# A change to a kernel

A Trainium2 kernel in raw Bass. Each change is traced through the code before it is run; then its result is given, and at the end why.

## The inputs

From the reference program:

~~~python
D_MODEL = 1024
BATCH = 1
SEQ = 256
DEPTH = 2
GRID_W = 64
CTX_LEN = 256
HEAD_DIM = 64
A_HEADS = 6
A_KV_HEADS = 2
A_GROUP = A_HEADS // A_KV_HEADS
WINDOW = 128
B_HEADS = 4
B_NOPE = 64
B_ROPE = 32
B_V = 64
B_Q_LORA = 256
B_KV_LORA = 128
C_HEADS = 6
C_KV_HEADS = 2
C_GROUP = C_HEADS // C_KV_HEADS
Q_BLOCK = 128
N_EXPERTS = 16
EXPERT_FF = 1024
CAPACITY_FACTOR = 2
N_BRANCHES = 3
ROPE_THETA = 10000.0
LN_EPS = 1e-5
RMS_EPS = 1e-6
ALPHA = (2 * DEPTH) ** 0.25
BETA = (8 * DEPTH) ** -0.25
A_SCALE = HEAD_DIM ** -0.5
B_SCALE = (B_NOPE + B_ROPE) ** -0.5
C_SCALE = HEAD_DIM ** -0.5
A_Q_W = A_HEADS * HEAD_DIM
A_KV_W = A_KV_HEADS * HEAD_DIM
C_Q_W = C_HEADS * HEAD_DIM
C_KV_W = C_KV_HEADS * HEAD_DIM
B_O_W = B_HEADS * B_V
IN_SIZES = (A_Q_W, A_KV_W, A_KV_W, B_Q_LORA, B_KV_LORA, B_ROPE, C_Q_W, C_KV_W, C_KV_W, N_BRANCHES * D_MODEL)
IN_W = sum(IN_SIZES)
BRANCH_W = A_Q_W + B_O_W + C_Q_W
kernel_name = "hybrid_diffusion_prefix_trunk"
def setup_inputs(seed: int = 0) -> dict:
    key = jax.random.key(seed)
    ks = jax.random.split(key, 24)
    nrm = lambda k, shape, scale: jax.random.normal(k, shape, jnp.float32) * scale
    gain = lambda k, shape: 1.0 + 0.02 * jax.random.normal(k, shape, jnp.float32)
    L = DEPTH
    return {
        "x": nrm(ks[0], (BATCH, SEQ, D_MODEL), 1.0),
        "c": nrm(ks[1], (BATCH, D_MODEL), 1.0),
        "ctx": nrm(ks[2], (BATCH, CTX_LEN, D_MODEL), 1.0),
        "c_ctx": nrm(ks[3], (D_MODEL,), 1.0),
        "w_ada": nrm(ks[4], (L, D_MODEL, 6 * D_MODEL), 0.5 * D_MODEL ** -0.5),
        "b_ada": nrm(ks[5], (L, 6 * D_MODEL), 0.01),
        "w_in": nrm(ks[6], (L, D_MODEL, IN_W), D_MODEL ** -0.5),
        "a_sink": nrm(ks[7], (L, A_HEADS), 0.5),
        "b_q_norm": gain(ks[8], (L, B_Q_LORA)),
        "b_kv_norm": gain(ks[9], (L, B_KV_LORA)),
        "b_w_uq": nrm(ks[10], (L, B_Q_LORA, B_HEADS * (B_NOPE + B_ROPE)), B_Q_LORA ** -0.5),
        "b_w_ukv": nrm(ks[11], (L, B_KV_LORA, B_HEADS * (B_NOPE + B_V)), B_KV_LORA ** -0.5),
        "c_q_norm": gain(ks[12], (L, HEAD_DIM)),
        "c_k_norm": gain(ks[13], (L, HEAD_DIM)),
        "w_branch": nrm(ks[14], (L, BRANCH_W, D_MODEL), A_Q_W ** -0.5),
        "w_out": nrm(ks[15], (L, D_MODEL, D_MODEL), BETA * D_MODEL ** -0.5),
        "ln1_g": gain(ks[16], (L, D_MODEL)),
        "ln1_b": nrm(ks[17], (L, D_MODEL), 0.01),
        "w_router": nrm(ks[18], (L, D_MODEL, N_EXPERTS), D_MODEL ** -0.5),
        "w_gate": nrm(ks[19], (L, N_EXPERTS, D_MODEL, EXPERT_FF), D_MODEL ** -0.5),
        "w_up": nrm(ks[20], (L, N_EXPERTS, D_MODEL, EXPERT_FF), D_MODEL ** -0.5),
        "w_down": nrm(ks[21], (L, N_EXPERTS, EXPERT_FF, D_MODEL), BETA * EXPERT_FF ** -0.5),
        "ln2_g": gain(ks[22], (L, D_MODEL)),
        "ln2_b": nrm(ks[23], (L, D_MODEL), 0.01),
    }
def setup_inputs(seed=0):
    import zlib
    import numpy as np
    out = dict(_drawn_inputs(seed))
    spreads = {}
    factors = {'ctx': 6.727,
     'c_ctx': 2.87,
     'b_ada': 8.0,
     'a_sink': 64.0,
     'b_q_norm': 8.0,
     'b_kv_norm': 8.0,
     'b_w_uq': 8.0,
     'b_w_ukv': 3.611,
     'c_q_norm': 8.0,
     'c_k_norm': 8.0,
     'ln1_b': 3.912,
     'ln2_b': 4.062}
    for name, (base, spread) in spreads.items():
        noise = np.random.default_rng([zlib.crc32(name.encode()), seed]).standard_normal(out[name].shape)
        drawn = base * np.exp(spread * noise) if base else spread * noise
        out[name] = __import__('jax').numpy.asarray(drawn.astype(out[name].dtype))
    for name, factor in factors.items():
        out[name] = (out[name] * factor).astype(out[name].dtype)
    return out
~~~

## The kernel

This version passes the check below. Parts that the changes do not touch are left out, as marked.

~~~python
import concourse.bass as bass
# ... lines 2 to 7 stand in the diff
P = 128
D = 1024
KT = D // P
DEPTH = 2
HD = 64
HEADS_A, HEADS_B = 6, 4
QK_B, ROPE_B = 96, 32
EXPERTS, CAP = 16, 32
ALPHA = (2 * DEPTH) ** 0.25
SCALE_AC, SCALE_B = HD ** -0.5, QK_B ** -0.5
LN_EPS, RMS_EPS = 1e-5, 1e-6
RING, SLOT = 8, 2048
ADA_BANK, TURN_BANK = 7, 6
GATE_COL = 1696
CHUNKS = {0: [(0, 512)], 1: [(512, 512)], 2: [(1056, 512)], 3: [(1024, 32), (1568, 128)]}
BRANCH_TILES = [(0, 3), (3, 5), (5, 8)]
SH1, SC1, G1, SH2, SC2, G2 = range(6)
C_ID, C_MASK, C_ROPE, C_IOTA, C_ALL = 0, 128, 640, 1024, 1056
# ... lines 26 to 28 left out
             ("P", 2, 0), ("TA", 3), ("P", 2, 1), ("TC", 0), ("P", 2, 2), ("TC", 1), ("P", 2, 3), ("TC", 2),
             ("TC", 3)]
PAIRS = [("A", 0), ("A", 2), ("A", 4), ("B", 0), ("B", 2), ("C", 0), ("C", 2), ("C", 4)]
def trunk(nc, x, c, ctx_in, c_ctx, w_ada, b_ada, w_in, a_sink, b_q_norm, b_kv_norm, b_w_uq, b_w_ukv, c_q_norm,
          c_k_norm, w_branch, w_out, ln1_g, ln1_b, w_router, w_gate, w_up, w_down, ln2_g, ln2_b, consts, out):
    es = ExitStack()
    with es:
        def sb(name, shape):
# ... lines 37 to 54 stand in the diff
        wr = sb("wr", [P, KT, EXPERTS])
        sink = sb("sink", [P, HEADS_A])
        nsink = sb("nsink", [P, HEADS_A])
        eps = sb("eps", [P, 2])
        krr = sb("krr", [P, 4, ROPE_B])
        small = sb("small", [P, 96])
        stats = sb("stats", [P, 2, 6])
        affn = sb("affn", [P, 2, 32])
        posn = sb("posn", [P, 2, 32])
        max8 = sb("max8", [32, 8])
        psum = es.enter_context(nc.psum_tensor("psum", [P, 8, 512], F32))
        mod_all = nc.dram_tensor("mod_all", (DEPTH, 2, 48, P), F32).ap()
        def part(t, at, *shape):
            n = 1
            for s in shape:
                n *= s
            v = t[:, at:at + n]
            if len(shape) == 2:
                v = v.rearrange("p (a b) -> p a b", b=shape[1])
            if len(shape) == 3:
                v = v.rearrange("p (a b c) -> p a b c", b=shape[1], c=shape[2])
            return v
        ident = cst[:, C_ID:C_ID + P]
        iota1 = cst[:, C_IOTA:C_IOTA + CAP]
        qT = {"A": part(A, 0, 6, 512), "C": part(A, 3072, 6, 512), "B": part(A, 6144, 4, 512)}
        kT = {"A": part(A, 8192, 512), "C": part(A, 8704, 512), "B": part(A, 9216, 4, 512)}
        V = {"A": part(A, 11264, 4, P), "C": part(A, 11776, 4, P), "B": part(A, 12288, 4, 256)}
        merged = part(A, 0, 4, D)
        mT = part(A, 4096, KT, 512)
        xsT = part(A, 0, KT, 1024)
        sil = part(A, 8192, 2, 512)
        hid = part(A, 9216, 2, 512)
        hidT = part(A, 10240, 2, 512)
        ysb = part(A, 11264, 2, 512)
        qpad = part(B, 0, 2, 768)
        knat = part(B, 1536, 2, P)
        cqn = part(B, 1792, 2, 384)
        qbn = part(B, 2560, 2, 384)
        kbn = part(B, 3328, 2, 384)
        oT = part(B, 0, KT, 512)
        YG = part(B, 0, 4, D)
        uq = part(PR, 0, 2, 384)
        ukv = part(PR, 768, 512)
# ... lines 98 to 103 stand in the diff
        m1, m2, sq, xg = (part(W, 512 * i, 512) for i in range(4))
# ... lines 105 to 112 stand in the diff
        topT = part(W, 3072, 4, 256)
        ohw = part(hT[:, :, :].rearrange("p a b -> p (a b)"), 0, 4, 512)
        ohT = part(hT[:, :, :].rearrange("p a b -> p (a b)"), 2048, 8, 256)
        bank_filled = [sem(f"bank_filled{b}") for b in range(8)]
        bank_drained = [sem(f"bank_drained{b}") for b in range(8)]
        slot_filled = [sem(f"slot_filled{s}") for s in range(RING)]
        slot_free = [sem(f"slot_free{s}") for s in range(RING)]
        consts_in = sem("consts_in")
        c_in = sem("c_in")
        zeros_set = sem("zeros_set")
        x_in = sem("x_in")
        proj_par_in = sem("proj_par_in")
        norm_par_in = sem("norm_par_in")
        router_in = sem("router_in")
        sink_in = sem("sink_in")
        bias_in = sem("bias_in")
        mod_stored = sem("mod_stored")
# ... lines 130 to 135 stand in the diff
        cqn_ready = sem("cqn_ready")
        qkb_ready = sem("qkb_ready")
        qk_ready = sem("qk_ready")
        pads_zero = sem("pads_zero")
        max_ready = sem("max_ready")
        prob_ready = sem("prob_ready")
        gate_used = sem("gate_used")
        merged_ready = sem("merged_ready")
# ... lines 144 to 155 left out
        y_used = sem("y_used")
        out_stored = sem("out_stored")
        dve_step = sem("dve_step")
        act_step = sem("act_step")
        pool_step = sem("pool_step")
        block = es.enter_context(nc.Block())
        groups = {}
# ... lines 163 to 169 stand in the diff
            return b
        def drained(eng, key):
            b, _, n = groups[key]
            eng.wait_ge(bank_drained[b], n)
        def second(eng, key):
            b, _, n = groups[key]
            eng.wait_ge(bank_drained[b], n - 1)
            return b
        def streams(l):
            return [0, 1] if l < DEPTH - 1 else [1]
        def tiles(l):
# ... lines 181 to 186 stand in the diff
            return 32 * (2 * l + s) if l == 0 else 64
        ADA_LATER = [(0, 1), (0, 2), (1, 0), (1, 1), (1, 2)]
        QKV_TURNS = 16
        ada_due = {}
        for n in range(8 * len(ADA_LATER)):
            at = n if n < QKV_TURNS else QKV_TURNS + (n - QKV_TURNS) * 11 // 4
            which = ADA_LATER[n // 8]
            ada_due.setdefault(at, {})["products"] = which + (n % 8,)
            if n % 8 == 7:
                ada_due.setdefault(at, {})["move"] = which
                ada_due.setdefault(at + 2, {})["turn"] = which
                if which[1] == 2:
                    ada_due.setdefault(at + 4, {})["rows"] = which[0]
        @block.tensor
        def _(pe):
            def begin(key, takers=1, bank=None):
                b = turn[0] % 6 if bank is None else bank
                if bank is None:
                    turn[0] += 1
                if drains[b]:
                    pe.wait_ge(bank_drained[b], drains[b])
                fills[b] += 1
                drains[b] += takers
                groups[key] = (b, fills[b], drains[b])
                return b
            def end(ins, b):
# ... lines 213 to 224 stand in the diff
                    ins.then_inc(slot_free[n % RING], 1)
                    event = (slot_free[n % RING], frees[n % RING])
                freed[n] = event
            def mm(o, a, b, start=True, stop=True):
                return nc.tensor.matmul(o, a, b, start=start, stop=stop, skip_group_check=True)
            def ada_products(l, third, k):
                if k == 0:
                    begin(("ada", l, third), bank=ADA_BANK)
                n, w = piece(w_ada[l, k * P:(k + 1) * P, third * 2048:(third + 1) * 2048], 2048)
                for g in range(4):
                    ins = mm(psum[32 * g:32 * g + 32, ADA_BANK, :], cs[:, k, :], w[:, 512 * g:512 * g + 512],
                             k == 0, k == KT - 1)
                if k == KT - 1:
                    free(n, event=end(ins, ADA_BANK))
                else:
                    free(n, ins)
            def ada_turn(l, third):
                drained(pe, ("ada", l, third))
                b = begin(("adaT", l, third), bank=TURN_BANK)
                for j in range(4):
                    ins = nc.tensor.transpose(psum[:, b, P * j:P * j + P], modrow[:, P * j:P * j + P], ident)
                end(ins, b)
            def ada_rows(l):
                pe.wait_ge(mod_cols, 3 * l + 3)
                b = begin(("adaR", l), bank=TURN_BANK)
                end(nc.tensor.transpose(psum[0:96, b, 0:P], modcol[:, l, :, :].rearrange("p s c -> p (s c)"), ident), b)
# ... lines 251 to 266 left out
            def qkv(l):
                held, turns = None, 0
                for step in QKV_STEPS:
                    kind, t = step[0], step[-1]
                    cut = l == DEPTH - 1 and t < 2
                    if kind == "P":
# ... lines 273 to 278 left out
                        lo = 384 if cut and ch in (0, 2) else 0
                        if ch == 1:
                            drained(pe, ("hT", l, t, 0))
                            drained(pe, ("hT", l, t, 1))
# ... lines 283 to 285 left out
                        event = end(ins, b)
# ... lines 287 to 295 left out
                    if kind == "U":
                        drained(pe, ("N", l, t))
# ... lines 298 to 321 left out
            def attention(l, s, step):
                nk = 2 if s == 0 else 4
                us = units(l, s)
                for i in range(len(us) + 5):
                    if i < len(us):
                        u, j, h, q = us[i]
                        br, head = PAIRS[j][0], PAIRS[j][1] + h
                        t = 2 * s + q
                        b = begin(("S", l, s, u))
                        if br == "B":
                            mm_in = qT["B"][0:QK_B, head, t * P:(t + 1) * P], kT["B"][0:QK_B, head, 0:nk * P]
                        else:
                            mm_in = qT[br][:, head, t * P:(t + 1) * P], kT[br][:, 0:nk * P]
                        if i == 0:
                            for tt in range(4):
                                drained(pe, ("TBk", l, tt))
                                drained(pe, ("TAr", l, tt))
                                drained(pe, ("TCr", l, tt))
                                if not (l == DEPTH - 1 and tt < 2):
                                    for name in ("TBq", "TAq", "TCq"):
                                        drained(pe, (name, l, tt))
                        end(mm(psum[:, b, 0:nk * P], *mm_in), b)
# ... lines 344 to 350 left out
                    if i >= 5 and us[i - 5][0] % 4 == 3:
                        u, j, _, _ = us[i - 5]
                        for v in range(u - 3, u + 1):
                            drained(pe, ("T", l, s, v))
                        b = begin(("O", l, s, j))
                        br, h0 = PAIRS[j]
                        for k in range(nk):
                            for h in (0, 1):
                                col = HD * (h0 + h if br == "B" else (h0 + h) // 3)
                                p = pT[:, (2 * j + h) % 3, :].rearrange("p (k q) -> p k q", q=256)
                                ins = mm(psum[HD * h:HD * h + HD, b, 0:256], V[br][:, k, col:col + HD], p[:, k, :],
# ... lines 362 to 390 stand in the diff
                for i in range(len(ts) + 3):
                    if i < len(ts):
                        t = ts[i]
                        pe.wait_ge(merged_ready, first_tile(l) + i + 1)
                        for j in (0, 1):
                            transposes(("M", l, t, j),
                                       [merged[:, t, k * P:(k + 1) * P] for k in range(4 * j, 4 * j + 4)])
                    if 1 <= i <= len(ts):
                        t = ts[i - 1]
                        if wo is None:
                            wo = [piece([w_out[l, 512 * h:512 * h + 512, 512 * n:512 * n + 512]], 4, 512)
                                  for n in (0, 1) for h in (0, 1)]
                        drained(pe, ("M", l, t, 0))
                        drained(pe, ("M", l, t, 1))
                        for n in (0, 1):
                            b = begin(("Y", l, t, n))
                            for k in range(KT):
                                ins = mm(psum[:, b, :], mT[:, k, t * P:(t + 1) * P], wo[2 * n + k // 4][1][:, k % 4, :],
                                         k == 0, k == KT - 1)
                            event = end(ins, b)
                        if i == len(ts):
                            for m, _ in wo:
                                free(m, event=event)
                    if 2 <= i <= len(ts) + 1:
                        pe.wait_ge(x_ready, 2 * first_tile(l) + i - 1)
                        x_transposes("h2T", l, ts[i - 2])
                    if i >= 3:
                        t = ts[i - 3]
                        drained(pe, ("h2T", l, t, 0))
                        drained(pe, ("h2T", l, t, 1))
# ... lines 421 to 435 left out
            def choose(l):
# ... lines 437 to 445 left out
                pe.wait_ge(onehot_ready, first_tile(l) + len(tiles(l)))
                gather(l, 0)
                pe.wait_ge(weighted_ready, first_tile(l) + len(tiles(l)))
                for t in tiles(l):
                    transposes(("OT", l, t), [ohw[:, t, g * P:(g + 1) * P] for g in range(4)])
            def experts(l):
                M = CAP * len(streams(l))
                G = P // M
                Wd = D // G
                def into(e):
                    bg = begin(("HG", l, e))
                    bu = begin(("HU", l, e))
                    if e in (0, 8):
                        for k in range(KT):
                            for s in streams(l):
                                drained(pe, ("XS", l, k, s, e // 8))
# ... lines 462 to 475 left out
                def down(e):
                    drained(pe, ("HT", l, e))
# ... lines 478 to 490 left out
                def scatter(g):
                    if g == 0:
                        for t in tiles(l):
                            drained(pe, ("OT", l, t))
# ... lines 495 to 516 left out
            b = begin("c", bank=ADA_BANK)
            end(nc.tensor.transpose(psum[:, b, 0:2 * KT], cin[:, :], ident[0:2 * KT, 0:2 * KT]), b)
            pe.wait_ge(bias_in, 32)
            b = begin("bias", bank=TURN_BANK)
            end(nc.tensor.transpose(psum[:, b, 0:48 * DEPTH], bias_rows[:, :], ident[0:48 * DEPTH, 0:48 * DEPTH]), b)
            for k in range(KT):
# ... lines 523 to 525 left out
            for l in range(DEPTH):
                for t in range(4):
# ... lines 528 to 530 left out
                    else:
                        pe.wait_ge(x_ready, 2 * first_tile(l - 1) + len(tiles(l - 1)) + t + 1)
                    x_transposes("hT", l, t)
                qkv(l)
                for s in streams(l):
                    step = attention(l, s, step)
                gates(l)
                project_and_route(l)
                choose(l)
# ... lines 540 to 546 stand in the diff
                    sp.dma_start(dst, src).then_inc(slot_filled[n % RING], 16)
                    continue
                if len(src) == 1:
                    sp.dma_start(dst, src[0].rearrange("(k p) n -> p k n", p=P)).then_inc(slot_filled[n % RING], 16)
                    continue
                at = 0
                for i, s in enumerate(src):
                    w = s.shape[1]
                    ins = sp.dma_start(dst[:, :, at:at + w], s.rearrange("(k p) n -> p k n", p=P))
# ... lines 556 to 559 left out
                    else:
                        ins.then_inc(slot_filled[n % RING], 16)
                    at += w
            sp.wait_ge(x_ready, 2 * first_tile(DEPTH))
            sp.dma_start(out.rearrange("b (t p) d -> p (b t) d", p=P), X[:, 2:4, :]).then_inc(out_stored, 16)
            sp.wait_ge(out_stored, 16)
        @block.gpsimd
        def _(pool):
# ... lines 568 to 570 left out
            pool.dma_start(X[:, 0:2, :], ctx_in.rearrange("b (t p) d -> p (b t) d", p=P)).then_inc(x_in, 16)
            pool.dma_start(X[:, 2:4, :], x.rearrange("b (t p) d -> p (b t) d", p=P)).then_inc(x_in, 16)
            def store_rows(l):
                drained(pool, ("adaR", l))
# ... lines 575 to 577 left out
            def norm_par(l, second):
# ... lines 579 to 587 left out
                at = 0
# ... lines 589 to 595 left out
            for l in range(DEPTH):
# ... lines 597 to 605 left out
                pool.dma_start(part(PR, 1664, HD), row(c_q_norm[l, :])).then_inc(proj_par_in, 16)
                pool.dma_start(part(PR, 1728, HD), row(c_k_norm[l, :])).then_inc(proj_par_in, 16)
# ... lines 608 to 614 left out
                pool.wait_ge(mod_stored, 16 * DEPTH)
                norm_par(l, False)
                pool.wait_ge(x_ready, 2 * first_tile(l) + len(tiles(l)))
                norm_par(l, True)
                M = CAP * len(streams(l))
                Wd = D * M // P
                for e in range(EXPERTS):
# ... lines 622 to 627 left out
                    for n in range(P // M):
                        for i, s in enumerate(streams(l)):
                            at = n * M + i * CAP
# ... lines 631 to 634 left out
        def _(act):
            act.dma_start(cin[0:KT, :], c_ctx.rearrange("(k p) -> k p", p=P)).then_inc(c_in, 16)
            act.dma_start(cin[KT:2 * KT, :], c[0, :].rearrange("(k p) -> k p", p=P)).then_inc(c_in, 16)
# ... lines 638 to 642 left out
            def run(ins):
                steps[0] += 1
                ins.then_inc(act_step, 1)
# ... lines 646 to 651 left out
            def ada_move(l, third):
# ... lines 653 to 655 left out
                nc.scalar.copy(modrow[:, :], psum[:, b, :]).then_inc(bank_drained[b], 1)
            def ada_hook(step):
# ... lines 658 to 660 left out
                if "rows" in due:
# ... lines 662 to 664 left out
                    nc.scalar.copy(mod_rows[:, :], psum[0:96, b, 0:P]).then_inc(bank_drained[b], 1)
# ... lines 666 to 675 left out
            def qkv(l):
                turns = 0
                for step in QKV_STEPS:
                    kind, t = step[0], step[-1]
                    cut = l == DEPTH - 1 and t < 2
                    cols = slice(t * P, (t + 1) * P)
# ... lines 682 to 701 left out
                    if kind == "P" and step[1] == 3:
                        b = filled(act, ("P", l, 3, t))
                        nc.scalar.copy(V["C"][:, t, :], psum[:, b, 32:160]).then_inc(bank_drained[b], 1)
                    if kind == "P" and step[1] == 2:
                        b = filled(act, ("P", l, 2, t))
                        lo = 384 if cut else 0
# ... lines 708 to 727 left out
                    if kind in ("TA", "TC"):
                        if not cut:
# ... lines 730 to 735 left out
                            nc.scalar.copy(kT[kind[1]][:, cols], psum[:, b, 256:384]).then_inc(bank_drained[b], 1)
                        else:
                            b = filled(act, (kind + "r", l, t))
                            nc.scalar.copy(kT[kind[1]][:, cols], psum[:, b, 0:P]).then_inc(bank_drained[b], 1)
            def attention(l, s, step):
                nk = 2 if s == 0 else 4
                us = units(l, s)
                for i in range(len(us) + 5):
                    if i < len(us):
                        u, j, h, q = us[i]
                        br, head = PAIRS[j][0], PAIRS[j][1] + h
# ... lines 747 to 760 left out
                    if 3 <= i < len(us) + 3:
# ... lines 762 to 764 left out
                        if hd >= 3:
                            filled(act, ("O", l, s, (hd - 3) // 2))
                        p = pT[:, hd % 3, :].rearrange("p (k q) -> p k q", q=256)
                        nc.scalar.copy(p[:, 0:nk, q * P:(q + 1) * P],
                                       psum[:, b, 0:nk * P].rearrange("p (k q) -> p k q", k=nk)) \
                            .then_inc(bank_drained[b], 1)
                    if i >= 5 and us[i - 5][0] % 4 == 3:
                        j = us[i - 5][1]
                        b = filled(act, ("O", l, s, j))
                        nc.scalar.copy(oT[:, j, 256 * s:256 * s + 256], psum[:, b, 0:256]) \
# ... lines 775 to 782 left out
            for l in range(DEPTH):
                n_gates = 6 * first_tile(l)
                for t in range(4):
                    if t == 0:
                        act.wait_ge(mod_cols, 1 if l == 0 else 6)
                    modulated("hT", l, t, SC1, SH1)
                qkv(l)
                if l == 0:
# ... lines 791 to 806 stand in the diff
                        for j in (0, 1):
                            b = filled(act, ("M", l, ts[i], j))
                            nc.scalar.copy(mT[:, 4 * j:4 * j + 4, ts[i] * P:(ts[i] + 1) * P],
                                           psum[:, b, :].rearrange("p (k q) -> p k q", k=4)) \
                                .then_inc(bank_drained[b], 1)
                    if 2 <= i <= len(ts) + 1:
                        if i == 2:
                            act.wait_ge(mod_cols, 3 * (l + 1))
                        modulated("h2T", l, ts[i - 2], SC2, SH2)
                    if i >= 3:
                        t = ts[i - 3]
                        col = 16 * (t // 2 - streams(l)[0])
# ... lines 819 to 823 left out
                    if 1 <= i <= len(ts):
                        norm_root(2 * first_tile(l) + i)
                M = CAP * len(streams(l))
                def gathered(half):
                    for k in range(KT):
                        for i, s in enumerate(streams(l)):
                            b = filled(act, ("XS", l, k, s, half))
                            dst = xsT[:, k, 8 * half * M:8 * half * M + 8 * M] \
                                .rearrange("p (e m) -> p e m", m=M)[:, :, CAP * i:CAP * i + CAP]
                            nc.scalar.activation(dst, psum[:, b, 0:256].rearrange("p (e m) -> p e m", m=CAP),
# ... lines 834 to 842 left out
                for e in range(EXPERTS):
# ... lines 844 to 852 left out
                    nc.scalar.copy(hidT[:, e % 2, 0:Wd], psum[:, b, 0:Wd]).then_inc(bank_drained[b], 1)
# ... lines 854 to 856 left out
        def _(dve):
            steps = [0]
            V_ = nc.vector
            def run(ins):
                steps[0] += 1
                ins.then_inc(dve_step, 1)
                dve.wait_ge(dve_step, steps[0])
            def mark(sem):
                V_.engine_nop().then_inc(sem, 1)
            def ada_columns(l, third):
                b = filled(dve, ("adaT", l, third))
                src = psum[:, b, :].rearrange("p (j g r) -> p g j r", j=4, g=4)
                bias = bias_cols[:, 48 * l + 16 * third:48 * l + 16 * third + 16].rearrange("p (g j) -> p g j", g=4)
                dst = modcol[:, l, :, 16 * third:16 * third + 16]
                for s in (0, 1):
                    ins = V_.tensor_tensor(dst[:, s, :].rearrange("p (g j) -> p g j", g=4), src[:, :, :, s], bias,
                                           ALU.add)
                run(ins)
                mark(bank_drained[b])
                if third != 1:
                    at = 8 if third == 0 else 0
# ... lines 878 to 892 left out
            def rope(t, xin, outs, h, half):
                at = C_ROPE + 192 * (t - 2) + (0 if half == 16 else 128)
# ... lines 895 to 903 left out
                for z in (0, 1):
                    ins = V_.tensor_tensor(o5[:, :, :, z, :], x5[:, :, :, 1 - z, :],
# ... lines 906 to 920 left out
            def qkv(l):
                turns = 0
                for step in QKV_STEPS:
# ... lines 924 to 930 left out
                    if kind == "P" and step[1] == 1:
# ... lines 932 to 940 left out
                        V_.scalar_tensor_tensor(cqn[:, i, 0:256], psum[:, b, 128:384], small[:, 20:21],
                                                gain_cq[:, 0:256], ALU.mult, ALU.mult).then_inc(rms_taken, 1)
                        V_.scalar_tensor_tensor(cqn[:, i, 256:384], psum[:, b, 384:512], small[:, 21:22],
                                                gain_cq[:, 256:384], ALU.mult, ALU.mult).then_inc(cqn_ready, 1)
                        mark(bank_drained[b])
                    if kind == "P" and step[1] == 3:
# ... lines 947 to 949 left out
                        else:
                            rope(t, psum[:, b, 0:ROPE_B], [(krr[:, t, :], lambda v: v[:, 0:ROPE_B])], 1, 8)
                            mark(bank_drained[b])
                    if kind == "U":
# ... lines 954 to 957 left out
                        if not cut:
                            b = filled(dve, ("UQ", l, t))
                            src = psum[:, b, 0:384].rearrange("p (h d) -> p h d", h=4)
                            if t < 2:
                                V_.tensor_copy(qb, src).then_inc(bank_drained[b], 1)
                            else:
# ... lines 964 to 967 left out
                                mark(bank_drained[b])
# ... lines 969 to 972 left out
                        drained(dve, ("P", l, 3, t))
                        V_.tensor_copy(kb[:, :, HD:], krr[:, t, :].unsqueeze(1).to_broadcast([P, 4, ROPE_B])) \
                            .then_inc(qkb_ready, 1)
                    if kind == "P" and step[1] == 0:
# ... lines 977 to 986 left out
                        mark(bank_drained[b])
                        mark(qk_ready)
                    if kind == "P" and step[1] == 2:
# ... lines 990 to 1001 left out
                        mark(bank_drained[b])
# ... lines 1003 to 1020 left out
            def attention(l, s, step):
                nk = 2 if s == 0 else 4
                us = units(l, s)
                for i in range(len(us) + 5):
                    if i < len(us):
                        u, j, h, q = us[i]
                        br, head = PAIRS[j][0], PAIRS[j][1] + h
# ... lines 1028 to 1033 left out
                        if br == "A":
                            V_.tensor_scalar(small[:, c4:c4 + 1], small[:, c4 + 3:c4 + 4], SCALE_AC,
                                             nsink[:, head:head + 1], ALU.mult, ALU.min).then_inc(max_ready, 1)
# ... lines 1037 to 1043 left out
                    if 1 <= i < len(us) + 1:
                        u, j, h, q = us[i - 1]
                        c4 = 64 + 4 * (u % 4)
                        drained(dve, ("S", l, s, u))
# ... lines 1048 to 1051 left out
                        V_.tensor_scalar(prob[:, u % 4, 0:nk * P], prob[:, u % 4, 0:nk * P],
                                         small[:, c4 + 2:c4 + 3], None, ALU.mult).then_inc(prob_ready, 1)
# ... lines 1054 to 1065 left out
            def project(l, i):
# ... lines 1067 to 1070 left out
                    for n in (0, 1):
                        b = filled(dve, ("Y", l, t, n))
                        ins = V_.tensor_tensor(lt[:, 512 * n:512 * n + 512], psum[:, b, :],
                                               gate_of[t // 2][:, 512 * n:512 * n + 512], ALU.mult)
                        ins.then_inc(bank_drained[b], 1)
                    drained(dve, ("Y", l, t, 1))
                    run(V_.scalar_tensor_tensor(lt, X[:, t, :], ALPHA, lt, ALU.mult, ALU.add))
                    layer_norm(l, t, 2 * first_tile(l) + i, lt)
            def affinity(l, i):
# ... lines 1080 to 1083 left out
                drained(dve, ("R", l, t))
# ... lines 1085 to 1087 left out
            def route(l):
# ... lines 1089 to 1099 left out
                mark(bank_drained[b])
# ... lines 1101 to 1105 left out
                V_.tensor_tensor(topT[0:R, 3, :], topT[0:R, 3, :], topT[0:R, 2, :], ALU.mult).then_inc(pos_ready, 1)
                b = filled(dve, ("PT", l))
                run(V_.tensor_copy(posn[:, :, 0:R], psum[:, b, 0:2 * R].rearrange("p (i r) -> p i r", i=2)))
                mark(bank_drained[b])
# ... lines 1110 to 1115 left out
                dve.wait_ge(onehot_ready, first_tile(l) + len(tiles(l)))
                for t in tiles(l):
                    col = 16 * (t // 2 - S0)
                    V_.tensor_tensor(ohw[:, t, :].rearrange("p (e m) -> p e m", m=CAP),
                                     onehot[:, t, :].rearrange("p (e m) -> p e m", m=CAP),
                                     affn[:, t % 2, col:col + 16].unsqueeze(2).to_broadcast([P, EXPERTS, CAP]),
                                     ALU.mult).then_inc(weighted_ready, 1)
            def experts(l):
                M = CAP * len(streams(l))
                Wd = D * M // P
                dve.wait_ge(norm_par_in, 160 * l + 160)
                def scatter(g):
                    for i, t in enumerate(tiles(l)):
                        for n in (0, 1):
                            b = filled(dve, ("SC", l, g, t, n))
                            cols = slice(512 * n, 512 * n + 512)
                            V_.tensor_tensor(X[:, t, cols], X[:, t, cols], psum[:, b, :], ALU.add) \
                                .then_inc(bank_drained[b], 1)
                        drained(dve, ("SC", l, g, t, 1))
                        if g == 3:
                            layer_norm(l, t, 2 * first_tile(l) + len(tiles(l)) + i, X[:, t, :])
                for e in range(EXPERTS + 1):
                    if e < EXPERTS:
                        b = filled(dve, ("HU", l, e))
                        drained(dve, ("HG", l, e))
# ... lines 1141 to 1144 left out
                        mark(bank_drained[b])
                    if e == 4:
                        for s in streams(l):
                            filled(dve, ("XS", l, KT - 1, s, 1))
                        for t in tiles(l):
                            run(V_.tensor_scalar(X[:, t, :], X[:, t, :], ALPHA, None, ALU.mult))
                    if e >= 5 and e % 4 == 1:
                        scatter(e // 4 - 1)
                    if e >= 1:
# ... lines 1154 to 1156 left out
                        V_.tensor_tensor(ysb[:, (e - 1) % 2, 0:Wd], psum[:, b, 0:Wd], gate_y[:, 0:Wd], ALU.mult) \
                            .then_inc(y_ready, 1)
                        mark(bank_drained[b])
# ... lines 1160 to 1162 left out
            V_.tensor_copy(bias_cols[:, :], psum[:, b, 0:48 * DEPTH]).then_inc(bank_drained[b], 1)
            drained(dve, "bias")
            ada_columns(0, 0)
            step = QKV_TURNS
            for l in range(DEPTH):
                dve.wait_ge(sink_in, 16 * (l + 1))
                run(V_.tensor_scalar(nsink[:, :], sink[:, :], -1.0, None, ALU.mult))
                for t in range(4):
                    modulated(l, t)
                qkv(l)
                if l == 0:
                    ada_hook(QKV_TURNS - 1)
# ... lines 1175 to 1197 stand in the diff
        "c_q_norm", "c_k_norm", "w_branch", "w_out", "ln1_g", "ln1_b", "w_router", "w_gate", "w_up", "w_down",
        "ln2_g", "ln2_b"]
def tables():
    import numpy as np
    grid_w, window = 64, 128
    t = np.zeros((P, C_ALL), np.float32)
    t[:, C_ID:C_ID + P] = np.eye(P)
    for q in (0, 1):
        pos = q * P + np.arange(P)
        far = np.abs(pos[:, None] - np.arange(256)[None, :]) > window
        t[:, C_MASK + 256 * q:C_MASK + 256 * q + 256] = np.where(far, -1e30, 0.0)
        at = C_ROPE + 192 * q
        for half in (16, 8):
            freqs = (np.float32(10000.0) ** (-np.arange(half, dtype=np.float32) / half)).astype(np.float32)
            for axis, p in enumerate((pos // grid_w, pos % grid_w)):
                ang = p.astype(np.float32)[:, None] * freqs
                a = at + 2 * half * axis
                t[:, a:a + 2 * half] = np.concatenate([np.cos(ang), np.cos(ang)], 1)
                t[:, a + 4 * half:a + 6 * half] = np.concatenate([-np.sin(ang), np.sin(ang)], 1)
            at += 8 * half
    t[:, C_IOTA:C_IOTA + CAP] = 1 + np.arange(CAP)
    return t
def kernel(**inputs):
# ... lines 1221 to 1225 left out
    for name in _INS:
        a = np.ascontiguousarray(inputs[name])
        arrays[f"in_{name}"] = a
        args.append(nc.dram_tensor(f"in_{name}", a.shape, F32, kind="ExternalInput").ap())
    arrays["in_tables"] = tables()
    args.append(nc.dram_tensor("in_tables", (P, C_ALL), F32, kind="ExternalInput").ap())
# ... lines 1232 to 1235 left out
~~~

## The check

Each version is built for the chip and then run in the instruction-level simulator with its race detector on. The run must end, and the outputs must be finite and agree with the reference within bounds. A version can fail by a data race, a semaphore race, a deadlock, NaN or inf, wrong values, a read of memory that it has not written, or a refusal by the build. The simulator fills memory that was never written with NaN and refuses most reads of bytes that still belong to an earlier tile.

## Change 1, to the kernel above

~~~diff
--- before.py
+++ after.py
@@ -2,6 +2,7 @@
 from concourse import mybir
 from contextlib import ExitStack
 F32 = mybir.dt.float32
+F32R = mybir.dt.float32r
 ALU = mybir.AluOpType
 ACT = mybir.ActivationFunctionType
 AX = mybir.AxisListType.X
@@ -37,18 +38,30 @@
             return es.enter_context(nc.sbuf_tensor(name, shape, F32))
         def sem(name):
             return es.enter_context(nc.semaphore(name))
-        ring = sb("ring", [P, RING, SLOT])
-        X = sb("X", [P, 4, D])
-        hT = sb("hT", [P, KT, 512])
-        A = sb("A", [P, 13312])
-        B = sb("B", [P, 4096])
-        PR = sb("PR", [P, 4096])
-        W = sb("W", [P, 4096])
+        arena = nc.sbuf_base + (-nc.sbuf_base) % 64
+        sizes = {"ring": RING * SLOT, "X": 4 * D, "hT": KT * 512, "A": 13312, "B": 4096, "PR": 4096, "W": 4096}
+        sb("arena", [P, sum(sizes.values()) + 16])
+        place, at = {}, arena
+        for name, n in sizes.items():
+            place[name] = at
+            at += 4 * n
+        def fixed(name, shape, dtype=F32, where=None, skip=0):
+            return nc.alloc_sbuf_tensor_at(name, shape, dtype, offset=place[where or name] + 4 * skip)
+        ring = fixed("ring", [P, RING, SLOT])
+        X = fixed("X", [P, 4, D])
+        hT = fixed("hT", [P, KT, 512])
+        A = fixed("A", [P, 13312])
+        B = fixed("B", [P, 4096])
+        PR = fixed("PR", [P, 4096])
+        W = fixed("W", [P, 4096])
+        ring_r = fixed("ring_r", [P, RING, SLOT], F32R, "ring")
+        h_hi = fixed("h_hi", [P, KT, 512], F32R, "A", 4096)
+        h_lo = fixed("h_lo", [P, KT, 512], F32R, "hT")
+        o_hi = fixed("o_hi", [P, KT, 512], F32R, "A", 8192)
+        o_lo = fixed("o_lo", [P, KT, 512], F32R, "B")
         cst = sb("cst", [P, C_ALL])
         cs = sb("cs", [P, KT, 32])
-        cin = sb("cin", [2 * KT, P])
         modrow = sb("modrow", [P, 512])
-        bias_rows = sb("bias_rows", [48 * DEPTH, P])
         bias_cols = sb("bias_cols", [P, 48 * DEPTH])
         modcol = sb("modcol", [P, DEPTH, 2, 48])
         mod_rows = sb("mod_rows", [96, P])
@@ -98,6 +111,7 @@
         gain_cq = part(PR, 1280, 384)
         gain_q = part(PR, 1664, HD)
         gain_k = part(PR, 1728, HD)
+        bias_rows, cin = part(PR, 3584, P)[0:48 * DEPTH, :], part(PR, 3712, P)[0:2 * KT, :]
         norm_g, norm_b = part(PR, 0, D), part(PR, D, D)
         gate_of = {0: part(PR, 2048, D), 1: part(PR, 3072, D)}
         gate_y = part(PR, 2048, 512)
@@ -105,8 +119,8 @@
         cqT = part(W, 2048, 3, 512)
         prob = part(PR, 0, 4, 512)
         pT = part(W, 0, 3, 1024)
-        sg = part(W, 0, 2, 512)
-        gtmp = part(W, 1024, 512)
+        sg = part(W, 0, 4, 512)
+        gtmp = part(W, 2048, 512)
         ln_t = part(W, 0, 2, D)
         onehot = part(W, 0, 4, 512)
         ones = part(W, 2560, 256)
@@ -130,6 +144,8 @@
         mod_cols = sem("mod_cols")
         part_in = sem("part_in")
         parts = [0]
+        split_high = sem("split_high")
+        split_low = sem("split_low")
         root_ready = sem("root_ready")
         sumsq_ready = sem("sumsq_ready")
         rms_taken = sem("rms_taken")
@@ -163,7 +179,8 @@
         fills, drains = [0] * 8, [0] * 8
         turn = [0]
         pieces, freed = [], []
-        frees = [0] * RING
+        frees, loads = [0] * RING, [0] * RING
+        splits = [[] for _ in range(DEPTH)]
         def filled(eng, key):
             b, n, _ = groups[key]
             eng.wait_ge(bank_filled[b], n)
@@ -181,6 +198,22 @@
             return [t for s in streams(l) for t in (2 * s, 2 * s + 1)]
         def first_tile(l):
             return sum(len(tiles(i)) for i in range(l))
+        def first_splits(l):
+            return 2 * len(tiles(l)) + 3
+        def split_base(l):
+            return sum(first_splits(i) + 15 for i in range(l))
+        h_hi_read, o_hi_read = part(A, 4096, KT, 512), part(A, 8192, KT, 512)
+        def split_order(l):
+            f = first_splits(l)
+            out = []
+            for s in range(6):
+                before = list(range(f)) if s == 0 else []
+                after = []
+                if s < 5:
+                    before += [f + 3 * s, f + 3 * s + 1]
+                    after = [f + 3 * s + 2]
+                out.append((before, after))
+            return out
         def units(l, s):
             return [(4 * j + 2 * h + q, j, h, q) for j in range(8) for h in (0, 1) for q in (0, 1)]
         def unit_base(l, s):
@@ -213,12 +246,27 @@
                 ins.then_inc(bank_filled[b], 1)
                 return (bank_filled[b], fills[b])
             def piece(src, *shape):
+                n = load(src, *shape)
+                pe.wait_ge(slot_filled[n % RING], 16 * loads[n % RING])
+                return n, pieces[n][0]
+            def load(src, *shape):
                 n = len(pieces)
-                dst = part(ring[:, n % RING, :], 0, *shape)
-                pieces.append((dst, src))
+                pieces.append((part(ring[:, n % RING, :], 0, *shape), src))
                 freed.append(None)
-                pe.wait_ge(slot_filled[n % RING], 16 * (n // RING + 1))
-                return n, dst
+                loads[n % RING] += 1
+                return n
+            def split_piece(l, src, *shape):
+                n = load(src, *shape)
+                pieces.append(None)
+                freed.append(None)
+                hi, lo = (part(ring_r[:, m % RING, :], 0, *shape) for m in (n + 1, n))
+                splits[l].append((pieces[n][0], hi, lo, part(ring[:, (n + 1) % RING, :], 0, *shape),
+                                  (n, 16 * loads[n % RING])))
+                return len(splits[l]), n, hi, lo
+            def split_rows(l, src, hi, hi_read, lo, t):
+                cols = slice(t * P, (t + 1) * P)
+                splits[l].append((src[:, :, cols], hi[:, :, cols], lo[:, :, cols], hi_read[:, :, cols], None))
+                return len(splits[l])
             def free(n, ins=None, event=None):
                 if event is None:
                     frees[n % RING] += 1
@@ -362,29 +410,69 @@
                                          k == 0, k == nk - 1)
                         end(ins, b)
                 return step
+            def mm3(o, a_hi, a_lo, b_hi, b_lo, first, last):
+                mm(o, a_hi, b_hi, first, False)
+                mm(o, a_hi, b_lo, False, False)
+                return mm(o, a_lo, b_hi, False, last)
             def gates(l):
-                for n in (0, 1):
-                    for br, (lo, hi) in enumerate(BRANCH_TILES):
-                        at = GATE_COL + br * D + n * 512
-                        wg = [piece([w_in[l, 512 * h:512 * h + 512, at:at + 512]], 4, 512) for h in (0, 1)]
-                        wb = piece([w_branch[l, lo * P:hi * P, n * 512:n * 512 + 512]], hi - lo, 512)
-                        for t in tiles(l):
-                            b = begin(("G", l, n, br, t))
-                            for k in range(KT):
-                                ins = mm(psum[:, b, :], hT[:, k, t * P:(t + 1) * P], wg[k // 4][1][:, k % 4, :], k == 0,
-                                         k == KT - 1)
-                            end(ins, b)
-                            if n == 0 and br == 0 and t == tiles(l)[0]:
-                                for s in streams(l):
-                                    for j in range(8):
-                                        drained(pe, ("O", l, s, j))
-                            b = begin(("BR", l, n, br, t))
-                            for k in range(lo, hi):
-                                ins = mm(psum[:, b, :], oT[:, k, t * P:(t + 1) * P], wb[1][:, k - lo, :], k == lo,
-                                         k == hi - 1)
-                            event = end(ins, b)
-                        for m, _ in wg + [wb]:
-                            free(m, event=event)
+                ts = tiles(l)
+                base = split_base(l)
+                h_split, o_split = {}, {}
+                ready = [0]
+                def need(number):
+                    if number > ready[0]:
+                        ready[0] = number
+                        pe.wait_ge(split_low, base + number)
+                sets = [(n, br) for n in (0, 1) for br in range(3)]
+                def gate_pieces(n, br):
+                    at = GATE_COL + br * D + n * 512
+                    return [split_piece(l, [w_in[l, 512 * h:512 * h + 512, at:at + 512]], 4, 512) for h in (0, 1)]
+                for n, br in sets:
+                    lo_k, hi_k = BRANCH_TILES[br]
+                    if (n, br) == (0, 0):
+                        h_split[ts[0]] = split_rows(l, hT, h_hi, h_hi_read, h_lo, ts[0])
+                        at = GATE_COL
+                        wg = [split_piece(l, [w_in[l, 0:512, at:at + 512]], 4, 512)]
+                        for t in ts[1:]:
+                            h_split[t] = split_rows(l, hT, h_hi, h_hi_read, h_lo, t)
+                        wg.append(split_piece(l, [w_in[l, 512:1024, at:at + 512]], 4, 512))
+                    else:
+                        wg = gate_pieces(n, br)
+                    wb = split_piece(l, [w_branch[l, lo_k * P:hi_k * P, n * 512:n * 512 + 512]], hi_k - lo_k, 512)
+                    if (n, br) == (0, 0):
+                        for t in ts:
+                            o_split[t] = split_rows(l, oT, o_hi, o_hi_read, o_lo, t)
+                    banks = {}
+                    for h in (0, 1):
+                        number, m, w_hi, w_lo = wg[h]
+                        for t in ts:
+                            cols = slice(t * P, (t + 1) * P)
+                            if h == 0:
+                                banks[t] = (begin(("G", l, n, br, t)), )
+                            need(number)
+                            need(h_split[t])
+                            b = banks[t][0]
+                            for k in range(4 * h, 4 * h + 4):
+                                ins = mm3(psum[:, b, :], h_hi[:, k, cols], h_lo[:, k, cols], w_hi[:, k % 4, :],
+                                          w_lo[:, k % 4, :], k == 0, k == KT - 1)
+                            if h == 1:
+                                event = end(ins, b)
+                        if h == 0:
+                            free(m, ins)
+                            freed[m + 1] = freed[m]
+                        else:
+                            freed[m] = freed[m + 1] = event
+                    number, m, w_hi, w_lo = wb
+                    for t in ts:
+                        cols = slice(t * P, (t + 1) * P)
+                        b = begin(("BR", l, n, br, t))
+                        need(number)
+                        need(o_split[t])
+                        for k in range(lo_k, hi_k):
+                            ins = mm3(psum[:, b, :], o_hi[:, k, cols], o_lo[:, k, cols], w_hi[:, k - lo_k, :],
+                                      w_lo[:, k - lo_k, :], k == lo_k, k == hi_k - 1)
+                        event = end(ins, b)
+                    freed[m] = freed[m + 1] = event
             def project_and_route(l):
                 ts = tiles(l)
                 wo = None
@@ -540,7 +628,10 @@
                 experts(l)
         @block.sync
         def _(sp):
-            for n, (dst, src) in enumerate(pieces):
+            for n, what in enumerate(pieces):
+                if what is None:
+                    continue
+                dst, src = what
                 if n >= RING:
                     sp.wait_ge(*freed[n - RING])
                 if not isinstance(src, list):
@@ -791,16 +882,28 @@
                     ada_hook(QKV_TURNS - 1)
                 for s in streams(l):
                     step = attention(l, s, step)
-                for n in (0, 1):
-                    for br in range(3):
-                        for t in tiles(l):
-                            b = filled(act, ("G", l, n, br, t))
-                            i = n_gates
-                            n_gates += 1
-                            if i >= 2:
-                                act.wait_ge(gate_used, i - 1)
-                            nc.scalar.activation(sg[:, i % 2, :], psum[:, b, :], ACT.Sigmoid) \
-                                .then_inc(bank_drained[b], 1)
+                drained(act, ("O", l, 1, 7))
+                def high(i):
+                    src, hi, _, _, where = splits[l][i]
+                    if where:
+                        m, count = where
+                        act.wait_ge(slot_filled[m % RING], count)
+                        if m + 1 >= RING:
+                            act.wait_ge(*freed[m + 1 - RING])
+                    nc.scalar.copy(hi, src).then_inc(split_high, 1)
+                for (before, after), (n, br) in zip(split_order(l), [(n, br) for n in (0, 1) for br in range(3)]):
+                    for i in before:
+                        high(i)
+                    for t in tiles(l):
+                        b = filled(act, ("G", l, n, br, t))
+                        i = n_gates
+                        n_gates += 1
+                        if i >= 4:
+                            act.wait_ge(gate_used, i - 3)
+                        nc.scalar.activation(sg[:, i % 4, :], psum[:, b, :], ACT.Sigmoid) \
+                            .then_inc(bank_drained[b], 1)
+                    for i in after:
+                        high(i)
                 ts = tiles(l)
                 for i in range(len(ts) + 3):
                     if i < len(ts):
@@ -1175,23 +1278,29 @@
                 for s in streams(l):
                     step = attention(l, s, step)
                 n_gates = 6 * first_tile(l)
-                for n in (0, 1):
-                    for br in range(3):
-                        for t in tiles(l):
-                            b = filled(dve, ("BR", l, n, br, t))
-                            drained(dve, ("G", l, n, br, t))
-                            i = n_gates
-                            n_gates += 1
-                            dst = merged[:, t, 512 * n:512 * n + 512]
-                            V_.tensor_tensor(dst if br == 0 else gtmp, sg[:, i % 2, :], psum[:, b, :], ALU.mult) \
-                                .then_inc(gate_used, 1)
-                            mark(bank_drained[b])
-                            if br:
-                                dve.wait_ge(gate_used, i + 1)
-                                ins = V_.tensor_tensor(dst, dst, gtmp, ALU.add)
-                                run(ins)
-                                if br == 2 and n == 1:
-                                    mark(merged_ready)
+                def low(i):
+                    src, _, lo, hi_read, _ = splits[l][i]
+                    dve.wait_ge(split_high, split_base(l) + i + 1)
+                    V_.tensor_tensor(lo, src, hi_read, ALU.subtract).then_inc(split_low, 1)
+                for (before, after), (n, br) in zip(split_order(l), [(n, br) for n in (0, 1) for br in range(3)]):
+                    for i in before:
+                        low(i)
+                    for t in tiles(l):
+                        b = filled(dve, ("BR", l, n, br, t))
+                        drained(dve, ("G", l, n, br, t))
+                        i = n_gates
+                        n_gates += 1
+                        dst = merged[:, t, 512 * n:512 * n + 512]
+                        V_.tensor_tensor(dst if br == 0 else gtmp, sg[:, i % 4, :], psum[:, b, :], ALU.mult) \
+                            .then_inc(gate_used, 1)
+                        mark(bank_drained[b])
+                        if br:
+                            dve.wait_ge(gate_used, i + 1)
+                            run(V_.tensor_tensor(dst, dst, gtmp, ALU.add))
+                            if br == 2 and n == 1:
+                                mark(merged_ready)
+                    for i in after:
+                        low(i)
                 route(l)
                 experts(l)
 _INS = ["x", "c", "ctx", "c_ctx", "w_ada", "b_ada", "w_in", "a_sink", "b_q_norm", "b_kv_norm", "b_w_uq", "b_w_ukv",
~~~

### Trace

1. Hunks in order.
   - `F32R` is added.
   - `sb("arena", ...)` with fixed offsets for ring, X, hT, A, B, PR, W, plus float32r views `ring_r`, `h_hi` (A 4096..8191), `h_lo` (hT), `o_hi` (A 8192..12287), `o_lo` (B).
   - `cin` and `bias_rows` move into PR 3712.. and 3584...
   - `sg` has four slots, W 0..2047. `gtmp` is at W 2048..2559.
   - Semaphores `split_high`, `split_low`; lists `loads`, `splits`; `first_splits`, `split_base`, `split_order`.
   - `piece` is divided into `load` and `split_piece`, which takes two ring slots. `split_rows` is added.
   - PE `gates` becomes three-product float32r matmuls.
   - The sync queue skips `None`.
   - ACT gains `high`, DVE gains `low`.

2. Space. Arena words are 16384+4096+4096+13312+3·4096 = 50176, plus 16, or 200768 bytes. The rest in bytes: cst 4224, cs 1024, modrow 2048, bias_cols 384, modcol 768, mod_rows 512, wr 512, sink and nsink 48, eps 8, krr 512, small 384, stats 48, affn 256, posn 256, max8 32, or 11016. The total of 211784 is below about 212,800 (about 208 KiB), and the roughly 1,000 bytes left cover small padding. Rounding the base up to 64 costs at most 63 bytes, and the 16 spare words hold 64.

3. Do the moved `bias_rows` and `cin` collide in PR? The projection parameters end at 1792 and `prob` at 2048. `gate_of[1]` covers 3072..4095, and `norm_par` follows `pool.wait_ge(mod_stored, 16 * DEPTH)`. The rows are stored after `drained(pool, ("adaR", l))`, and PE issues that transpose after the "c" and "bias" transposes. MATMULs complete in program order, as the Trainium skill's TensorE page states, so both reads are over.

4. Which writes hit attention data? `h_hi` covers the tail of qT C and qT B. `o_hi` covers kT, V A and V C. ACT first does `drained(act, ("O", l, 1, 7))`. That bank is drained after PE filled it, and that O group is PE's last attention work for either layer. All S and O reads are done. The same wait covers ACT's own oT copies, since ACT's queue is strict FIFO and the last copy has completed.

5. hT has a DVE writer as well as an ACT writer. Is ACT's read in `high` ordered behind DVE? PE waited for both hT banks to drain before projecting, and ACT has since waited on later PE fills. The order is transitive. `low` writes `h_lo` over hT only after `split_high` counts ACT's read, and PE's fp32 reads of hT in qkv ended earlier.

6. Split numbers, layer 0, four tiles. Tile 0 is 1, wg0 2, tiles 1 to 3 are 3, 4, 5, wg1 6, wb 7, o tiles 8..11, and `first_splits` = 11. Each later set adds three, giving 26, equal to f+15. Layer 1 has two tiles: 1, 2, 3, wg1 4, wb 5, o tiles 6, 7, and f = 7. Its base is 26. `split_order` takes indices f, f+1 before set 0, f+2 after it, and ends with s=4 at f+12, f+13, f+14. Consumers and producers agree in order and count. `need` may skip a wait only for a number at or below one already awaited on an ordered DVE counter.

7. Ring. Take set 0 at piece r: wg0 r,r+1; wg1 r+2,r+3; wb r+4,r+5; set 1 wg0 r+6,r+7; set 1 wg1 r+8,r+9. The load into r+8 awaits `freed[r]`, and ACT's hi write awaits `freed[r+1]`, which copies it. Both are the `slot_free` increment on the last h=0 matmul. Set 1 wb (r+10, r+11) awaits the fill event ending wg1. Set 2 wg0 (r+12, r+13) awaits the end of set 0's BR. An odd start that wraps 7 to 0 works, since both indices take `% RING` separately.

8. Does the missing DMA on every second slot upset counts? `loads` increments only for real loads, and `piece` waits on 16·loads. The old n // RING + 1 is gone from it. The multi-source branch is partly left out, and the printed part increments by 16 once. A slot's next load needs PE's use, which needs `split_low`, then `split_high`, then ACT's `slot_filled` wait. No two loads of one slot are in flight, so no increment can stand in for another.

9. Does DVE read DMA bytes without a `slot_filled` wait? `low(i)` waits `split_high` ≥ base+i+1, and that increment sits on an ACT copy issued behind the DMA wait. Source and `lo` are the same elements of slot n, written in place one for one by a tensor_tensor, which has no two-port mode. PE waits `split_low`. Closed.

10. Deadlock, set 0. ACT's `before` list ends with set 1 wg1, which needs PE's h=0 matmuls. Those need splits 1..5 only, already listed ahead, and four banks drained by attention. PE passes. For set 1, with G of set 0 taken as rotation banks 0..3, BR takes 4,5,0,1, and 0,1 await sigmoids of set 0. G of set 1 takes 2,3,4,5: 2,3 from sigmoids, 4,5 from DVE's BR products. ACT's set 1 `before` (set 2 wg0, wg1) needs BR of set 0 and h=0 of set 1, neither needing a later sigmoid. A middle set repeats this. Set 5 has empty lists.

11. Could sg block? `act.wait_ge(gate_used, i - 3)` at i=4 needs 1, DVE's use of slot 0. At i=23 it needs 20, use of number 19, which shared slot 3. DVE reaches those before its next `after` and `before` lists, so no cycle forms. `gtmp` at W 2048 overlays pT and cqT, both finished, and stops where `ones` begins at 2560. `ln_t` overlays all of sg, but DVE read each sg slot first.

12. Accumulation. G groups for four tiles stay open across h, in four different banks. `mm3` passes `first` only to the hi·hi product at k=0, so the bits of a bank are cleared once. The last product at k=7 stops. Operands are 128 by 128 and 128 by 512, both float32r, output fp32 in one bank.

13. Values. `hi` is written as float32r and read back through the fp32 names, so `lo` is the true remainder. The dropped lo·lo term is small. Branch index k−lo_k matches the load, and `merged` keeps its order. Every float32r operand is written under its own float32r name by ACT or DVE.

14. Later reuse: mT over `h_hi` follows M transposes issued after all gates; xsT, sil and YG come later still. `wo` loads wait on `freed` entries that every h=0, h=1 and wb branch fills.

15. No fault was found. The riskiest access is ACT's write of `hi` into slot m+1, which no DMA guards. It is closed by `act.wait_ge(*freed[m + 1 - RING])`. Left over is the builder's acceptance of the fixed-address aliases, on which the Trainium skill does not say. The forecast is a pass.

Verdict before the run: it passes the check (chance of passing: 80 in 100).

### Result

The version read memory that it had not written, or went out of bounds.

~~~text
RuntimeError: Attempt to read data for sbuf tensor A_52 (id: 10) accessed memory that's potentially conflicting with
  - h_hi_57 (line 49, 
~~~

## Trying a fix

The message, cut after "(line 49, ", refuses a read made through tensor A of bytes conflicting with h_hi, and line 49 is the allocation inside `fixed`. In `high`, ACT writes `hi` under the name h_hi. `low` then reads the same bytes through `hi_read`, which `h_hi_read = part(A, 4096, KT, 512)` supplies. Waiting on `split_high` orders the read but leaves the bytes with h_hi. The change set this off with `V_.tensor_tensor(lo, src, hi_read, ALU.subtract)`. The same line reads o_hi through A and ring_r through ring, so both would fail next. The repair must read each high part under the name that wrote it. Taking `hi` from the tuple inside `low` does so for weights, h and o together. `src` keeps its fp32 name, whose writer used that name.

~~~diff
--- before.py
+++ after.py
@@ -1280,7 +1280,7 @@
                 n_gates = 6 * first_tile(l)
                 def low(i):
-                    src, _, lo, hi_read, _ = splits[l][i]
+                    src, hi, lo, _, _ = splits[l][i]
                     dve.wait_ge(split_high, split_base(l) + i + 1)
-                    V_.tensor_tensor(lo, src, hi_read, ALU.subtract).then_inc(split_low, 1)
+                    V_.tensor_tensor(lo, src, hi, ALU.subtract).then_inc(split_low, 1)
                 for (before, after), (n, br) in zip(split_order(l), [(n, br) for n in (0, 1) for br in range(3)]):
                     for i in before:
~~~

The subtraction now reads h_hi, o_hi or ring_r, each last written by ACT under that name, with addresses, counts and space unchanged. PE already reads the parts that way, and later phases rewrite A, B, hT and ring under their own names before reading. The new risk is a float32r input beside an fp32 one in a DVE instruction. A stricter overlap test on the interleaved columns of hT and h_lo, or a hidden ring wait fault, could still show. A pass is likelier than not. Chance of passing: 66 in 100.

The patched version passed the check.

The run confirms that the patched version passes the check; it was not run on a chip. The patch only quiets the check: `hi` and `hi_read` name the same bytes, and addresses, waits and order stay as they were. The read's declared type becomes float32r, which the run accepted. It gives up no overlap and no part of the change. "so both would fail next" was reached by no run. `h_hi_read, o_hi_read` and the `hi_read` entries are left unused and could be deleted.

## Why change 1 failed

The rule is the stated check's: most reads are refused when their bytes still belong to another tensor, and a semaphore that orders the read does not change the owner. Before the change `ring`, `hT`, `A` and `B` had separate allocations, and every overlay was a `part` view of one tensor, so writer and reader shared its name. Only the checker objects: the Trainium skill's SBUF page describes an operand as a start address and step/count pairs, with no tensor name. A chip was not run.

The trace in hindsight. Step 13 missed the fault in its own words: "`hi` is written as float32r and read back through the fp32 names". As a description of the code this is true. It stated the faulty access and used it only to argue that the remainder is right. Its closing check covered one direction, float32r operands written under float32r names. It never asked who had last written the bytes behind an fp32 name.

Step 9 looked at DVE's source and `lo` but skipped the third operand, `hi_read`. Setting its definition beside `nc.scalar.copy(hi, src)` and the stated refusal would have shown the failure at `low(0)`.

Step 15 left open the builder's acceptance of the aliases, which is a different question from the simulator's check of ownership on a read. It also ranked the guarded write into slot m+1 as the riskiest access. Recounting the 211784 bytes, the 11 and 7 first splits and the ring distances in step 7 gives the same numbers, and the patched version passed with all of them unchanged.

To carry over. When a change lays several named SBUF tensors over the same bytes, list for each read the name that last wrote those bytes. Under this checker most reads through another tensor are refused even when a semaphore orders them. A `part` view counts as the tensor it is cut from.
